# A change to a kernel

A Trainium2 kernel in Tile. Each change is traced through the code before it is run; then its result is given, and at the end why.

## The inputs

From the reference program:

~~~python
D_MODEL = 1024
BATCH = 1
SEQ = 512
DEPTH = 1
HEAD_DIM = 64
N_HEADS_A = 8
N_KV_A = 2
GQA_GROUP = N_HEADS_A // N_KV_A
N_HEADS_B = 8
WIDTH_A = N_HEADS_A * HEAD_DIM
WIDTH_B = N_HEADS_B * HEAD_DIM
KV_WIDTH_A = N_KV_A * HEAD_DIM
IN_WIDTH = WIDTH_A + 2 * KV_WIDTH_A + 3 * WIDTH_B
D_FF = 2816
CONV_WIDTH = 3
GRID_W = 64
ROPE_THETA = 10000.0
ROPE_AXIS_DIM = HEAD_DIM // 2
Q_BLOCK = 128
DIL_BLOCK = 64
DILATED_PATTERNS = ((128, 1), (512, 4), (2048, 16))
NORM_EPS = 1e-6
NEG_INF = -1e30
CTX_LEN = 256
EPS = 1e-6
MIX_WIDTH = D_MODEL
SSD_INNER = MIX_WIDTH // 2
SSD_HEAD_DIM = 64
SSD_HEADS = SSD_INNER // SSD_HEAD_DIM
SSD_GROUPS = 2
SSD_HEADS_PER_GROUP = SSD_HEADS // SSD_GROUPS
SSD_STATE = 128
CONV_WIDTH_2 = 5
CONV_DIM = SSD_INNER + 2 * SSD_GROUPS * SSD_STATE
CHUNK = 128
DT_MIN = 0.001
DT_MAX = 0.1
ATTN_WIDTH = MIX_WIDTH - SSD_INNER
ATTN_Q_HEADS = ATTN_WIDTH // HEAD_DIM
ATTN_KV_HEADS = 2
Q_PER_KV = ATTN_Q_HEADS // ATTN_KV_HEADS
WINDOW = 128
TOP_K = 2
def setup_inputs(seed=0):
    out = dict(first_inputs(seed))
    for name, value in second_inputs(seed + 1).items():
        if name != "x":
            out[name + "_2"] = value
    return out
def setup_inputs(seed=0):
    import zlib
    import numpy as np
    out = dict(_drawn_inputs(seed))
    spreads = {}
    factors = {'conv_b': 4.175,
     'ctx_2': 4.016,
     'b_ada_2': 3.927,
     'norm1_2': 8.0,
     'conv_b_2': 8.0,
     'd_skip_2': 200.0,
     'ssd_norm_2': 8.0,
     'attn_sinks_2': 8.0,
     'norm2_2': 7.364,
     'b_group_2': 8.0,
     'b_expert_2': 8.0,
     'norm_final_2': 23.6}
    for name, (base, spread) in spreads.items():
        noise = np.random.default_rng([zlib.crc32(name.encode()), seed]).standard_normal(out[name].shape)
        drawn = base * np.exp(spread * noise) if base else spread * noise
        out[name] = jnp.asarray(drawn.astype(out[name].dtype))
    for name, factor in factors.items():
        out[name] = (out[name] * factor).astype(out[name].dtype)
    return out
~~~

## The kernel

This version passes the check below. Parts that the changes do not touch are left out, as marked.

~~~python
from contextlib import ExitStack
import numpy as np
import concourse.bass as bass
import concourse.tile as tile
from concourse import mybir
from concourse.bass import ds
# ... lines 7 to 12 stand in the diff
PSUM = bass.MemoryType.PSUM
P = 128
T = 512
D = 1024
NT = T // P
# ... lines 18 to 21 left out
NCTX = 256
# ... lines 23 to 25 left out
NEG = -1e30
def _tables():
# ... lines 28 to 47 left out
    mask2 = np.where(dist <= 128, 0.0, NEG)
    iota256 = np.broadcast_to(np.arange(256)[None], (P, 256))
    slot = np.arange(16)[None] * P + p
    parts = {
        "ident": (p == j), "triF": (p <= j), "triB": (p >= j), "triS": (p < j), "triG": (p > j),
        "ones": np.ones((P, P)), "ca": tok(ca), "sa": tok(sa), "cb": tok(cb), "sb": tok(sb),
        "mask2": mask2, "iota256": iota256, "slot": slot,
# ... lines 55 to 58 left out
    off, at = {}, 0
# ... lines 60 to 65 left out
    bias = []
# ... lines 67 to 78 left out
    off, at = {}, 0
# ... lines 80 to 84 left out
_ROFF, _NR = _offsets(_ROW)
def _layout(i):
# ... lines 87 to 90 left out
    r = {"x": a["x"][0], "ctx": a["ctx_2"][0], "const": _CONST, "bias": _BIAS}
# ... lines 92 to 99 left out
    z, xbc, dt, q, k, v = np.split(w, np.cumsum([512, 1024, 16, 512, 128]), axis=1)
# ... lines 101 to 117 left out
    r["vec"] = np.concatenate([vec[n] for n, _ in _VEC], 1)
    b = a["b_ada_2"][0]
    row = {"qag": a["qa_norm_g"][_PERM], "kag": a["ka_norm_g"][_PERM], "dtb": a["dt_bias_2"].reshape(-1),
           "alog": a["a_log_2"].reshape(-1), "dskip": a["d_skip_2"].reshape(-1), "sink": a["attn_sinks_2"].reshape(-1),
           "rb": np.concatenate([a["b_group_2"][0], a["b_expert_2"][0]]),
# ... lines 123 to 128 stand in the diff
        self.dbg = dbg or {}
        self.n = 0
    def dump(self, name, ap):
        if name in self.dbg:
            self.nc.gpsimd.dma_start(self.dbg[name], ap)
    def name(self, s):
        self.n += 1
# ... lines 136 to 143 stand in the diff
    def v(self, name, i=None, n=1):
        o, w = _VOFF[name]
        return self.vec[:, o:o + w] if i is None else self.vec[:, o + i:o + i + n]
    def open_wp(self, es, wbufs, hbufs, **kw):
        self.wbufs, self.hbufs = wbufs, hbufs
        self.wp = self.pool(es, self.name("wp"), **kw)
    def evac(self, i):
        return False
    def wsplit(self, src, n):
        nc = self.nc
        raw = self.wp.tile([P, 1088], F32, tag="wraw", bufs=self.wbufs, name=self.name("wraw"))
        nc.sync.dma_start(raw[:, :n], src)
        h = self.wp.tile([P, 1088], F32R, tag="wh", bufs=self.hbufs, name=self.name("wh"))
        l = self.wp.tile([P, 1088], F32R, tag="wl", bufs=self.hbufs, name=self.name("wl"))
        nc.scalar.activation(h[:, :n], raw[:, :n], AF.Copy)
        nc.vector.tensor_tensor(l[:, :n], raw[:, :n], h[:, :n], ALU.subtract)
        return h, l
    def wraw(self, src, n):
        raw = self.wp.tile([P, 1088], F32, tag="wraw", bufs=self.wbufs, name=self.name("wraw"))
        self.nc.sync.dma_start(raw[:, :n], src)
        return raw
    def mm3(self, ps, lh, ll, rh, rl, first, last):
        mm = self.nc.tensor.matmul
        mm(ps, lh, rh, start=first, stop=False, skip_group_check=True)
        mm(ps, lh, rl, start=False, stop=False, skip_group_check=True)
        mm(ps, ll, rh, start=False, stop=last, skip_group_check=True)
    def rstd(self, ss, scale, n, pool):
        nc = self.nc
        v = pool.tile([P, 16], F32, tag="rs_v", bufs=3, name=self.name("rsv"))
        nc.vector.tensor_scalar(v[:, :n], ss, scale, EPS, op0=ALU.mult, op1=ALU.add)
# ... lines 174 to 176 left out
    def rownorm(self, xt, pool, junk):
        nc = self.nc
        ss = pool.tile([P, 16], F32, tag="rs_s", bufs=6, name=self.name("rss"))
        nc.scalar.activation(junk, xt, AF.Square, accum_out=ss[:, :1])
        return self.rstd(ss[:, :1], 1.0 / D, 1, pool)
    def rope(self, out, xin, cos, sin, nt, nh, pool):
# ... lines 183 to 186 left out
        for t in range(nt):
# ... lines 188 to 191 left out
            nc.vector.tensor_tensor(a1, xi, cos[:, t, None, :].to_broadcast([P, nh, 64]), ALU.mult)
            nc.gpsimd.tensor_tensor(a2[:, :, :32], xi[:, :, 32:], sin[:, t, None, :32].to_broadcast([P, nh, 32]), ALU.mult)
            nc.gpsimd.tensor_tensor(a2[:, :, 32:], xi[:, :, :32], sin[:, t, None, 32:].to_broadcast([P, nh, 32]), ALU.mult)
            nc.vector.tensor_tensor(out[:, t], a1, a2, ALU.add)
    def headnorm(self, out, psv, nt, nh, pool):
# ... lines 197 to 202 left out
        nc.vector.reduce_sum(out=ss[:, :g], in_=sq[:, :g * 64].rearrange("p (g d) -> p g d", d=64), axis=AX.X)
        r = self.rstd(ss[:, :g], 1.0 / 64, g, pool)
        for t in range(nt):
            nc.vector.tensor_tensor(out[:, t], psv[:, t], r[:, t * nh:(t + 1) * nh, None].to_broadcast([P, nh, 64]), ALU.mult)
    def transT(self, tok, c0, nt=NT, tag="tp"):
        ps = self.ps(tag)
        for t in range(nt):
            self.nc.tensor.transpose(ps[:, t * P:(t + 1) * P], tok[:, t, c0:c0 + P], self.c("ident"))
        return ps
    def stack(self, st, ps, e, n, scale):
        nc = self.nc
        src = ps[64 * e:64 * e + 64, :n]
        if isinstance(scale, float):
            nc.scalar.activation(st[0:64, :n], src, AF.Copy, scale=scale)
            s2 = scale
        else:
            nc.scalar.activation(st[0:64, :n], src, AF.Copy, scale=scale[64 * e:64 * e + 64])
            s2 = scale[0:64]
        nc.vector.scalar_tensor_tensor(st[64:128, :n], src, s2, st[0:64, :n], op0=ALU.mult, op1=ALU.subtract)
    def swap(self, st2, st, n):
        self.nc.gpsimd.tensor_copy(st2[0:64, :n], st[64:128, :n])
        self.nc.gpsimd.tensor_copy(st2[64:128, :n], st[0:64, :n])
# ... lines 225 to 231 stand in the diff
        nconst = _CONST.shape[1]
        self.const = cp.tile([P, nconst], F32, name="const")
        self.vec = cp.tile([P, _NV], F32, name="vec")
        self.row = cp.tile([P, _NR - 3 * D], F32, name="row")
        self.mhalf = cp.tile([P, 16], F32, name="mhalf")
# ... lines 237 to 240 left out
        self.qbg8 = cp.tile([P, 1], F32, name="qbg8")
    def setup2(self, pool):
# ... lines 243 to 246 left out
        nc.scalar.dma_start(self.row, A["row"][:, :_NR - 3 * D].to_broadcast([P, _NR - 3 * D]))
        for i, g in ((0, "qag"), (2, "kag")):
            o, _ = _ROFF[g]
# ... lines 250 to 252 left out
            nc.vector.tensor_tensor(self.tabs[:, i], ca, gr[:, None, :].to_broadcast([P, NT, 64]), ALU.mult)
            nc.vector.tensor_tensor(self.tabs[:, i + 1, :, :32], sa[:, :, :32], gr[:, None, 32:].to_broadcast([P, NT, 32]), ALU.mult)
            nc.vector.tensor_tensor(self.tabs[:, i + 1, :, 32:], sa[:, :, 32:], gr[:, None, :32].to_broadcast([P, NT, 32]), ALU.mult)
        nc.vector.tensor_scalar(self.tabs[:, 0:2], self.tabs[:, 0:2], 0.125, None, op0=ALU.mult)
        nc.vector.tensor_scalar(self.qbg8, self.v("qbg"), 0.125, None, op0=ALU.mult)
    def norm_transpose(self, src, nt, tp, H, L, scale, bias=None, F=None):
        nc = self.nc
        xn = []
        for t in range(nt):
# ... lines 262 to 264 left out
            xn.append(xh)
        w = nt * P
        for k in range(NK):
            ps = self.ps("tp")
            for t in range(nt):
                nc.tensor.transpose(ps[:, t * P:(t + 1) * P], xn[t][:, k * P:(k + 1) * P], self.c("ident"))
            if F is not None:
                nc.scalar.activation(F[:, k, :w], ps[:, :w], AF.Identity, scale=scale(k), bias=bias(k))
            elif bias is None:
                nc.scalar.activation(H[:, k, :w], ps[:, :w], AF.Copy, scale=scale(k))
                nc.vector.scalar_tensor_tensor(L[:, k, :w], ps[:, :w], scale(k), H[:, k, :w], op0=ALU.mult, op1=ALU.subtract)
# ... lines 276 to 295 left out
    def softmax(self, S_ps, pool, bias=None):
        nc = self.nc
        nm = pool.tile([P, 4], F32, tag="nm", bufs=4, name=self.name("nm"))
        pt = pool.tile([P, 512], F32, tag="pt", bufs=3, name=self.name("pt"))
# ... lines 300 to 306 left out
        nc.scalar.activation(pt, src, AF.Exp, bias=nm[:, 0:1], accum_out=nm[:, 2:3])
# ... lines 308 to 311 left out
        ps = self.ps("tp")
        for k in range(4):
            self.nc.tensor.transpose(ps[:, k * P:(k + 1) * P], pt[:, k * P:(k + 1) * P], self.c("ident"))
# ... lines 315 to 318 left out
    def attention(self, pool, getq, getk, getv, mH, mL, gain, bias=None):
# ... lines 320 to 323 left out
        for pr in range(4):
            qs, ks, bt = nxt
            o = self.ps("o")
            for qt in range(NT):
                if qt == 1 and pr < 3:
                    nxt = prep(pr + 1)
                PTs = []
                for e in range(2):
                    S = self.ps("s")
                    nc.tensor.matmul(S, qs[e][:, qt * P:(qt + 1) * P], ks[e][0], start=True, stop=False)
                    nc.tensor.matmul(S, qs[e][:, qt * P:(qt + 1) * P], ks[e][1], start=False, stop=True)
                    pt = self.softmax(S, pool, bt[e][:, 384 - P * qt:896 - P * qt] if bias else None)
                    PT = pool.tile([P, 512], F32, tag="PT", bufs=5, name=self.name("PT"))
# ... lines 337 to 366 left out
    def block1_attention(self, es):
# ... lines 368 to 373 left out
        with ExitStack() as e1:
# ... lines 375 to 389 left out
            st = self.pool(es, "st1")
# ... lines 391 to 422 left out
            kS = []
# ... lines 424 to 435 left out
                        a = st.tile([P, 512], F32R, tag="qs", bufs=4, name=self.name("qs"))
# ... lines 437 to 456 left out
        def bias(h):
            b = st.tile([P, 896], F32, tag="bias", bufs=4, name=self.name("bias"))
# ... lines 459 to 473 left out
    def ffn(self, es):
# ... lines 475 to 482 left out
        tp = self.pool(es, "fft")
        for lo, hi in ((0, 6), (6, 12), (12, 17), (17, 22)):
            gH, gL = [], []
            for i in range(lo, hi):
                uu = []
                for g in range(2):
# ... lines 489 to 497 left out
                    nc.scalar.activation(u, ps, AF.Identity, scale=cw[1], bias=self.v("cb", ch))
# ... lines 499 to 502 left out
                    uu.append(u)
# ... lines 504 to 506 left out
                nc.scalar.activation(h, uu[0], AF.Copy)
                nc.gpsimd.tensor_tensor(l, uu[0], h, op=ALU.subtract)
                gH.append(h)
                gL.append(l)
            nk = hi - lo
            for c in range(2):
                pss = [self.ps(g) for g in ("s", "s", "tp", "tp")]
                for k0 in range(0, nk, 2):
                    m = min(2, nk - k0)
                    wh, wl = [x[:, :m * 512].rearrange("p (k n) -> p k n", k=m) for x in self.wsplit(A["wd"][c][:, lo + k0:lo + k0 + m, :], m * 512)]
                    for t in range(NT):
                        for k in range(m):
                            kk = k0 + k
                            self.mm3(pss[t], gH[kk][:, t * P:(t + 1) * P], gL[kk][:, t * P:(t + 1) * P], wh[:, k, :], wl[:, k, :], kk == 0, kk == nk - 1)
# ... lines 521 to 524 left out
    def open2(self, es, es2):
        cp = self.cp2 = self.pool(es, "cp2", side="right")
        self.modT = cp.tile([P, 48, 2], F32, name="modT")
        self.g1b = cp.tile([P, D], F32, name="g1b")
        self.g2b = cp.tile([P, D], F32, name="g2b")
        self.aff = [cp.tile([P, 8], F32, name=f"aff{i}") for i in range(3)]
# ... lines 531 to 536 stand in the diff
        self.v2 = kv.tile([P, 6, P], F32, name="v2")
    def open_ctx(self, es):
        self.ap = self.pool(es, "adap", side="right")
        self.cA = self.pool(es, "ctxA", side="right")
        self.ces = es
# ... lines 542 to 545 left out
    def ada(self):
        nc, A, tp = self.nc, self.A, self.ap
        for t, n in ((self.g1b, "bg1"), (self.g2b, "bg2")):
            o, w = _ROFF[n]
            nc.scalar.dma_start(t, A["row"][:, o:o + w].to_broadcast([P, w]))
        nc.vector.tensor_scalar(self.cwh[:, :40], self.v("cw2"), 0.5, None, op0=ALU.mult)
# ... lines 552 to 557 stand in the diff
        nc.vector.scalar_tensor_tensor(sc, th, 1.0, self.v("cc"), op0=ALU.add, op1=ALU.mult)
        nc.vector.tensor_scalar(sc, sc, 0.5, None, op0=ALU.mult)
        s3 = sc.rearrange("p (k c) -> p k c", c=2)
        for r in range(3):
# ... lines 562 to 570 left out
            for j in range(4):
                nc.scalar.activation(mr[32 * j:32 * j + 2, :], ps[32 * j:32 * j + 2, :], AF.Copy)
            pt = self.ps("o")
            for b in range(4):
                nc.tensor.transpose(pt[:, b * P:(b + 1) * P], mr[:, b * P:(b + 1) * P], self.c("ident"))
            m = self.modT[:, r * 16:(r + 1) * 16, :]
            nc.vector.tensor_copy(m.rearrange("p (j b) c -> p b j c", j=4), pt.rearrange("p (b j q) -> p b j q", b=4, q=32)[:, :, :, :2])
            nc.vector.tensor_tensor(m, m, self.v("bada")[:, r * 16:(r + 1) * 16, None].to_broadcast([P, 16, 2]), ALU.add)
            if r > 0:
                g, j0 = (self.g1b, 0) if r == 1 else (self.g2b, 2)
                for j in range(2):
                    pb = self.ps("o")
                    q = 32 * (j0 + j)
                    nc.tensor.matmul(pb, self.c("ident")[:, q:q + 1].to_broadcast([P, P]), mr, start=True, stop=True)
                    o = g[:, j * 512:(j + 1) * 512]
                    nc.vector.tensor_tensor(o, pb, o, ALU.add)
            for i, (rr, blk, col, g) in enumerate(((0, 8, 0, "n1"), (0, 8, 1, "n1"), (2, 32, 0, "n2"))):
                if rr == r:
                    nc.vector.scalar_tensor_tensor(self.aff[i], self.modT[:, blk:blk + 8, col], 1.0, self.v(g), op0=ALU.add, op1=ALU.mult)
# ... lines 590 to 592 left out
    def rw(self, name):
        o, w = _ROFF[name]
        return self.row[:, o:o + w]
    def conv5(self, out, ps, ct, n, pool):
# ... lines 597 to 600 left out
        nc.scalar.activation(t[:, :n], ps, AF.Identity, scale=w(2), bias=self.cwh[:, 40 + ct:41 + ct])
# ... lines 602 to 609 left out
        k = [pool.tile([P, 64], F32, tag=f"sp{i}", bufs=1, name=self.name("sp"))[:, :n] for i in range(4)]
        e, s, s2, p = k
        nc.vector.scalar_tensor_tensor(e, z, -1.0, z, op0=ALU.mult, op1=ALU.max)
        nc.scalar.activation(e, e, AF.Exp, scale=-1.0)
# ... lines 614 to 623 left out
    def tok_layout(self, xsT, BT, xs_tok, B_tok, nch, tag="tp"):
# ... lines 625 to 628 left out
                nc.tensor.transpose(ps[:, i * P:(i + 1) * P], xsT[i][:, c * P:(c + 1) * P], self.c("ident"))
# ... lines 630 to 634 left out
                    nc.tensor.transpose(ps[:, (2 * c + g) * P:(2 * c + g + 1) * P], BT[:, g, (c0 + c) * P:(c0 + c + 1) * P], self.c("ident"))
            nc.vector.tensor_copy(B_tok[:, c0:c0 + 2, :].rearrange("p c n -> p (c n)"), ps)
    def decays(self, dt, nch, cp, tp, tag="tp"):
        nc = self.nc
        n = nch * 8
        nc.vector.tensor_tensor(dt, dt, self.rw("dtb")[:, None, :].to_broadcast([P, nch, 16]), ALU.add)
        self.softplus(dt.rearrange("p c h -> p (c h)"), nch * 16, tp)
        mk = lambda s: cp.tile([P, 2, nch, 8], F32, name=self.name(s))
        a, acs, eacs, etot, dec = mk("a"), mk("acs"), mk("eacs"), mk("etot"), mk("dec")
        eA = self.expA.rearrange("p (d h) -> p d h", d=2)
        dt4 = dt.rearrange("p c (d h) -> p d c h", d=2)
        for d in range(2):
            nc.vector.scalar_tensor_tensor(a[:, d], dt4[:, d], -1.0, eA[:, d, None, :].to_broadcast([P, nch, 8]), op0=ALU.mult, op1=ALU.mult)
        ps = self.ps(tag)
        af = a.rearrange("p d c h -> p d (c h)")
        nc.tensor.matmul(ps[:, 0:n], self.c("triF"), af[:, 0], start=True, stop=True)
        nc.tensor.matmul(ps[:, n:2 * n], self.c("triB"), af[:, 1], start=True, stop=True)
        nc.tensor.matmul(ps[:, 2 * n:4 * n], self.c("ones"), a.rearrange("p d c h -> p (d c h)"), start=True, stop=True)
        nc.tensor.matmul(ps[:, 4 * n:5 * n], self.c("triG"), af[:, 0], start=True, stop=True)
        nc.tensor.matmul(ps[:, 5 * n:6 * n], self.c("triS"), af[:, 1], start=True, stop=True)
        fl = lambda x: x.rearrange("p d c h -> p (d c h)")
        nc.vector.tensor_copy(fl(acs), ps[:, :2 * n])
        nc.scalar.activation(fl(eacs), fl(acs), AF.Exp)
        nc.scalar.activation(fl(etot), ps[:, 2 * n:4 * n], AF.Exp)
        nc.scalar.activation(fl(dec), ps[:, 4 * n:6 * n], AF.Exp)
        for d in range(2):
            nc.vector.tensor_tensor(dec[:, d], dec[:, d], dt4[:, d], ALU.mult)
        return a, acs, eacs, etot, dec
    def state(self, xs_tok, B_tok, dec, d, c, tp, tag="s"):
# ... lines 664 to 667 left out
        ps = self.ps(tag)
# ... lines 669 to 676 left out
    def context(self):
        nc, A, tp = self.nc, self.A, self.cA
        xsT = [tp.tile([P, NCTX], F32, name=f"cxs{i}") for i in range(4)]
        BT = tp.tile([P, 2, NCTX], F32, name="cBT")
        dt = tp.tile([P, 2, 16], F32, name="cdt")
        kt = tp.tile([P, 2, P], F32, name="ckt")
        with ExitStack() as e1:
# ... lines 684 to 701 left out
                            nc.tensor.transpose(ps[:, (2 * j + t) * P:(2 * j + t + 1) * P], xc[:, t, (k0 + j) * P:(k0 + j + 1) * P], self.c("ident"))
# ... lines 703 to 705 left out
            with ExitStack() as e2:
                t2 = self.pool(e2, "ctxv", side="right")
                for c in range(3):
                    ps = self.ps("o")
                    for half in range(2):
                        w = self.craw(A["w2"][c][:, 4 * half:4 * half + 4, :], 1024)[:, :1024].rearrange("p (k n) -> p k n", k=4)
                        for i in range(2):
                            for k in range(4):
                                kk = 4 * half + k
                                nc.tensor.matmul(ps[:, i * NCTX:(i + 1) * NCTX], w[:, k, i * P:(i + 1) * P], hcT[:, kk, :],
                                                 start=kk == 0 and i == 0, stop=kk == NK - 1, skip_group_check=True)
                    for i in range(2):
                        ct = 2 * c + i
                        self.conv5(xsT[ct] if ct < 4 else BT[:, ct - 4, :], ps[:, i * NCTX:(i + 1) * NCTX], ct, NCTX, t2)
                ws = [self.craw(A["w2k"][:, 4 * half:4 * half + 4, :], 1088).rearrange("p (k n) -> p k n", k=4) for half in range(2)]
                for t in range(2):
# ... lines 722 to 724 left out
                    nc.scalar.activation(kt[:, t, :], ps[:, :P], AF.Copy)
                    nc.scalar.activation(self.v2[:, 4 + t, :], ps[:, P:2 * P], AF.Copy)
                    nc.vector.tensor_copy(dt[:, t, :], ps[:, 2 * P:272])
        self.kstack2(self.transT(kt, 0, 2, "o"), 512, 256)
        with ExitStack() as e1:
            tp = self.pool(e1, "ctxC", side="right")
            xs_tok = tp.tile([P, 2, 512], F32, name="cxst")
            B_tok = tp.tile([P, 2, 256], F32, name="cBt")
            self.tok_layout(xsT, BT, xs_tok, B_tok, 2, "o")
            a, acs, eacs, etot, dec = self.decays(dt, 2, tp, tp, "o")
            for d, order in ((0, (0, 1)), (1, (1, 0))):
                h = self.h0[d]
                ps = self.state(xs_tok, B_tok, dec, d, order[0], tp, "o")
                nc.scalar.activation(h, ps, AF.Copy)
                ps = self.state(xs_tok, B_tok, dec, d, order[1], tp, "o")
                self.advance(h, h, etot, d, order[1], ps)
        for d in range(2):
            self.dump(f"h0{d}", self.h0[d])
    def kstack2(self, ps, o, n):
        nc = self.nc
        for e in range(2):
            a, b = self.kS[e]
            src = ps[64 * e:64 * e + 64, :n]
            nc.scalar.activation(a[0:64, o:o + n], src, AF.Copy)
            nc.vector.tensor_tensor(a[64:128, o:o + n], src, a[0:64, o:o + n], ALU.subtract)
            nc.gpsimd.tensor_copy(b[0:64, o:o + n], a[64:128, o:o + n])
            nc.gpsimd.tensor_copy(b[64:128, o:o + n], a[0:64, o:o + n])
    def block2_mix(self):
        nc, A = self.nc, self.A
# ... lines 754 to 760 stand in the diff
        qtok = sp.tile([P, NT, 512], F32, name="q2")
        dt = sp.tile([P, NT, 16], F32, name="dt2")
        with ExitStack() as e1:
            hp = self.pool(e1, "hx")
            hH = hp.tile([P, NK, T], F32R, name="hxH")
            hL = hp.tile([P, NK, T], F32R, name="hxL")
            with ExitStack() as e2:
                tp = self.pool(e2, "hxt")
# ... lines 769 to 774 stand in the diff
                    wh, wl = [x[:, :1024].rearrange("p (k n) -> p k n", k=4) for x in self.wsplit(A["w2"][c][:, 4 * half:4 * half + 4, :], 1024)]
                    for i in range(2):
# ... lines 777 to 779 left out
                for i in range(2):
                    ct = 2 * c + i
                    o = xsT[ct] if ct < 4 else BT[:, ct - 4, :] if ct < 6 else CT[:, ct - 6, :]
# ... lines 783 to 786 left out
            def kvdt(t, ps):
                kn = tp.tile([P, P], F32, tag="kn2", bufs=2, name=self.name("kn2"))
                nc.scalar.activation(kn, ps[:, :P], AF.Copy)
                nc.scalar.activation(self.v2[:, t, :], ps[:, P:2 * P], AF.Copy)
                nc.vector.tensor_copy(dt[:, t, :], ps[:, 2 * P:272])
                self.rope(kt[:, t:t + 1, :].rearrange("p t (h d) -> p t h d", d=64), kn.rearrange("p (t h d) -> p t h d", t=1, d=64),
                          cb[:, t:t + 1], sb[:, t:t + 1], 1, 2, tp)
# ... lines 794 to 800 stand in the diff
                    th = tp.tile([P, 512], F32, tag="cvt", bufs=2, name=self.name("zth"))
                    nc.scalar.activation(th, ps, AF.Tanh, scale=0.5)
                    nc.vector.scalar_tensor_tensor(sz[:, 2 * u:2 * u + 2, c * 256:(c + 1) * 256], th.rearrange("p (t n) -> p t n", t=2), 1.0,
                                                   ps.rearrange("p (t n) -> p t n", t=2), op0=ALU.add, op1=ALU.mult)
                return f
            def qf(c):
                def f(u, ps):
                    qn = tp.tile([P, 512], F32, tag="cv", bufs=2, name=self.name("qn2"))
                    nc.scalar.activation(qn, ps, AF.Copy)
# ... lines 810 to 816 left out
        self.wes.close()
        mes = ExitStack()
        mx = self.pool(mes, "mx2")
        self.mH = mx.tile([P, 8, T], F32R, name="m2H")
        self.mL = mx.tile([P, 8, T], F32R, name="m2L")
        with ExitStack() as e1:
# ... lines 823 to 830 stand in the diff
            for i in range(4):
                ps = self.ps("tp")
                for c in range(4):
                    nc.tensor.transpose(ps[:, c * P:(c + 1) * P], sz[:, c, i * P:(i + 1) * P], self.c("ident"))
                g = self.gsh[:, i:i + 1]
                nc.scalar.activation(self.mH[:, i, :], ps, AF.Copy, scale=g)
                nc.vector.scalar_tensor_tensor(self.mL[:, i, :], ps, g, self.mH[:, i, :], op0=ALU.mult, op1=ALU.subtract)
            self.dump("ssd", sz)
        es.close()
        self.es2.close()
        with ExitStack() as e1:
            self.open_wp(e1, 3, 2)
            tp = self.pool(e1, "op2t")
            for c in range(4):
                ws = [[x[:, :1024].rearrange("p (k n) -> p k n", k=4) for x in self.wsplit(A["wo2"][s, c], 1024)] for s in range(2)]
                for u in range(2):
                    ps = self.ps()
                    for j in range(2):
                        t = 2 * u + j
                        for k in range(8):
                            wh, wl = ws[k // 4]
                            self.mm3(ps[:, j * 256:(j + 1) * 256], self.mH[:, k, t * P:(t + 1) * P], self.mL[:, k, t * P:(t + 1) * P], wh[:, k % 4, :], wl[:, k % 4, :], k == 0, k == 7)
                    tmp = tp.tile([P, 512], F32, tag="tmp", bufs=2, name=self.name("tmp"))
                    o = self.xt[:, 2 * u:2 * u + 2, c * 256:(c + 1) * 256]
                    t3 = tmp.rearrange("p (t n) -> p t n", t=2)
                    nc.vector.tensor_tensor(t3, ps.rearrange("p (t n) -> p t n", t=2), self.g1b[:, None, c * 256:(c + 1) * 256].to_broadcast([P, 2, 256]), ALU.mult)
# ... lines 857 to 864 stand in the diff
            for d in range(2):
                c = n if d == 0 else 3 - n
# ... lines 867 to 877 stand in the diff
        q3 = lambda x: x.rearrange("p (h q) -> p h q", q=64)
        cs = slice(c * P, (c + 1) * P)
# ... lines 880 to 922 stand in the diff
        nc.scalar.activation(t3, sz[:, c, :], AF.Square, accum_out=ss[:, :1])
        r = self.rstd(ss[:, :1], 1.0 / 2048, 1, tp)
        nc.vector.tensor_scalar(sz[:, c, :], sz[:, c, :], r[:, :1], None, op0=ALU.mult)
    def q2stack(self, tp, qtok, pr):
        ps = self.transT(qtok, pr * P)
        r = []
        for e in range(2):
            q = tp.tile([P, T], F32R, tag="q2s", bufs=4, name=self.name("q2s"))
            self.stack(q, ps, e, T, 0.125)
            r.append(q)
        return r
# ... lines 934 to 986 stand in the diff
        self.xH = rp.tile([P, NT, D], F32R, name="xH")
        self.xL = rp.tile([P, NT, D], F32R, name="xL")
# ... lines 989 to 993 left out
        with ExitStack() as e1:
            tp = self.pool(e1, "rt", side="right")
# ... lines 996 to 999 left out
            for t in range(NT):
# ... lines 1001 to 1003 left out
                nc.scalar.activation(self.xH[:, t, :], xh, AF.Copy)
                nc.gpsimd.tensor_tensor(self.xL[:, t, :], xh, self.xH[:, t, :], op=ALU.subtract)
                xn.append(xh)
            for k in range(NK):
                ps = self.ps("tp")
                for t in range(NT):
                    nc.tensor.transpose(ps[:, t * P:(t + 1) * P], xn[t][:, k * P:(k + 1) * P], self.c("ident"))
                nc.scalar.activation(h2T[:, k, :], ps, AF.Identity, scale=self.aff[2][:, k:k + 1], bias=self.modT[:, 24 + k, 0:1])
# ... lines 1012 to 1022 left out
            TT(lg, ps[:, :144].rearrange("p (t e) -> p t e", t=NT), self.rw("rb")[:, None, :].to_broadcast([P, NT, 36]), ALU.add)
# ... lines 1024 to 1026 left out
            def first_max(src, n):
                m, eq, ix, oh = new(NT), new(NT, n), new(NT), new(NT, n)
                V.reduce_max(out=m, in_=src, axis=AX.X)
                TT(eq, src, m[:, :, None].to_broadcast([P, NT, n]), ALU.is_equal)
                STT(eq, eq, -64.0, io[:, None, :n].to_broadcast([P, NT, n]), op0=ALU.mult, op1=ALU.add)
                V.tensor_reduce(out=ix, in_=eq, axis=AX.X, op=ALU.min)
# ... lines 1033 to 1041 left out
            pr = new(NT, 4, 8)
# ... lines 1043 to 1047 left out
            m2, i2, _ = first_max(sel, 8)
# ... lines 1049 to 1059 left out
            E = new(2 * NT, 32)
# ... lines 1061 to 1067 left out
                nc.tensor.matmul(o, self.c("triS"), As[:, t], start=True, stop=t == 0)
# ... lines 1069 to 1077 left out
            cn, nb, c2 = new(32), new(32, 4), new(32)
# ... lines 1079 to 1105 left out
            for i, src in enumerate((self.dest, wk)):
                for k in range(2):
                    pt = self.ps("tp")
                    for t in range(NT):
                        nc.tensor.transpose(pt[:, t * P:(t + 1) * P], src[:, k, t:t + 1].to_broadcast([P, P]), self.c("ident"))
# ... lines 1111 to 1146 left out
        nc.scalar.activation(th, pg, AF.Tanh, scale=0.5)
        nc.vector.scalar_tensor_tensor(th, th, 1.0, pg, op0=ALU.add, op1=ALU.mult)
        nc.vector.tensor_tensor(th, pu, th, ALU.mult)
        ps = self.ps("tp")
        for f in range(4):
            nc.tensor.transpose(ps[:, f * P:(f + 1) * P], th[:, f * P:(f + 1) * P], self.c("ident"))
        at = tp.tile([P, 4, P], F32, tag="at", bufs=2, name=self.name("at"))
# ... lines 1154 to 1166 left out
                ps = self.ps("tp")
# ... lines 1168 to 1170 left out
    def open_mw(self, es):
        self.mbufs = 9
        self.mw = self.pool(es, "mwp", reuse_waits="tile")
# ... lines 1174 to 1211 left out
    def overflow(self):
        nc, tc, A = self.nc, self.tc, self.A
        with ExitStack() as e1:
# ... lines 1215 to 1218 left out
            nc.vector.tensor_scalar(slot, self.c("slot")[:, :1], float(NE * CAP), None, op0=ALU.add)
            n = nc.values_load(self.nov[0:1, :], min_val=0, max_val=16)
            with tc.For_i(0, n, 1) as i:
                e = nc.values_load(self.ovexp[0:1, ds(i, 1)], engines=[mybir.EngineType.SP], min_val=0, max_val=NE - 1)
                def wload(W, a, b):
                    w = tp.tile([P, 2048], F32, tag="ow", bufs=4, name=self.name("ow"))
                    nc.sync.dma_start(w, W[ds(e, 1), :, a:b, :].rearrange("a p k n -> p (a k n)"))
# ... lines 1226 to 1231 left out
                for W in (A["mg"], A["mu"]):
                    ps = self.ps()
                    for half in range(2):
                        w = wload(W, 4 * half, 4 * half + 4).rearrange("p (k n) -> p k n", k=4)
# ... lines 1236 to 1238 left out
                    gu.append(ps)
# ... lines 1240 to 1251 left out
    def final(self, es):
        nc, A = self.nc, self.A
        tp = self.pool(es, "fin")
        nf = tp.tile([P, D], F32, name="nfb")
        o, w = _ROFF["nf"]
        nc.scalar.dma_start(nf, A["row"][:, o:o + w].to_broadcast([P, w]))
# ... lines 1258 to 1260 left out
            nc.vector.scalar_tensor_tensor(y, self.xt[:, t, :], r[:, :1], nf, op0=ALU.mult, op1=ALU.mult)
            nc.sync.dma_start(self.out[t * P:(t + 1) * P, :], y)
    def run(self):
# ... lines 1264 to 1272 stand in the diff
                    self.ffn(e2)
# ... lines 1274 to 1279 stand in the diff
                self.route(e)
                self.moe()
                mes.close()
                self.overflow()
            with ExitStack() as e:
                self.final(e)
_INS = ["x", "ctx", "const", "bias", "vec", "row", "w1", "wo1", "wu", "wd", "wada", "w2", "w2k", "wo2", "wr", "mg", "mu", "md"]
# ... lines 1287 to 1297 left out
~~~

## The check

Each version is built for the chip and then run in the instruction-level simulator with its race detector on. The run must end, and the outputs must be finite and agree with the reference within bounds. A version can fail by a data race, a semaphore race, a deadlock, NaN or inf, wrong values, a read of memory that it has not written, or a refusal by the build. The simulator fills memory that was never written with NaN and refuses most reads of bytes that still belong to an earlier tile. Tile gives a tile its slot at its first write; tiles of one tag take their slots in the order in which the code first writes them, while other ready work may be reordered; a deadlock over slots is found when the kernel is built. The race detector takes semaphore waits and drains, with what follows from them, as order. Queue order serves between TensorE's matmuls and transposes, except in the row-tile case below; on another engine it does not order a compute instruction's write after an earlier compute instruction's read, whatever the distance. It also counts as data races, when nothing orders them, two engines on one PSUM bank and 32-partition quadrant, reads included; two matmuls from different row tiles of one tiling mode into one bank and quadrant; and two Pool instructions in which different Q7 cores both read or both write the same 16 partitions, the cores being counted from each operand's start partition. A wait on an engine's compute instruction covers its earlier compute instructions. Most reads of SBUF or PSUM bytes last written under another tensor's name are refused, padding included.

## Change 1, to the kernel above

~~~diff
--- before.py
+++ after.py
@@ -7,6 +7,7 @@
 F32 = mybir.dt.float32
 F32R = mybir.dt.float32r
 I32 = mybir.dt.int32
+BF16 = mybir.dt.bfloat16
 AF = mybir.ActivationFunctionType
 ALU = mybir.AluOpType
 AX = mybir.AxisListType
@@ -123,6 +124,7 @@
            "bg1": b[2 * D:3 * D], "bg2": b[5 * D:6 * D], "nf": a["norm_final_2"]}
     r["row"] = np.concatenate([row[n] for n, _ in _ROW])[None]
     return {k: c(v) for k, v in r.items()}
+PS1 = dict(mm=3, s=2, tp=2, o=1)
 class K:
     def __init__(self, tc, A, out, dbg=None):
         self.tc, self.nc, self.A, self.out = tc, tc.nc, A, out
@@ -136,8 +138,11 @@
         return f"{s}_{self.n}"
     def pool(self, es, name, bufs=1, **kw):
         return es.enter_context(self.tc.tile_pool(name=name, bufs=bufs, **kw))
+    def open_ps(self, es, **bufs):
+        self.psb = bufs
+        self.psp = self.pool(es, self.name("psp"), 1, space=PSUM)
     def ps(self, tag="mm"):
-        return self.psp.tile([P, 512], F32, tag=tag, bufs={"mm": 3, "s": 2, "tp": 2, "o": 1}[tag], name=self.name("ps"))
+        return self.psp.tile([P, 512], F32, tag=tag, bufs=self.psb[tag], name=self.name("ps"))
     def c(self, name):
         o, w = _COFF[name]
         return self.const[:, o:o + w]
@@ -225,7 +230,6 @@
     def setup(self, es):
         self.es = es
         nc, A = self.nc, self.A
-        self.psp = self.pool(es, "psp", 1, space=PSUM)
         cp = self.cp = self.pool(es, "cp")
         self.wes = ExitStack()
         self.open_wp(self.wes, 3, 2)
@@ -531,6 +535,9 @@
         self.cwh = cp.tile([P, 48], F32, name="cwh")
         self.gsh = cp.tile([P, 4], F32, name="gsh")
         self.expA = cp.tile([P, 16], F32, name="expA")
+        self.nsink = cp.tile([P, 8], F32, name="nsink")
+        self.identb = cp.tile([P, P], BF16, name="identb")
+        self.maskb = cp.tile([P, 2, P], BF16, name="maskb")
         kv = self.pool(es2, "kvp", side="right")
         self.h0 = [kv.tile([P, 512], F32, name=f"h0_{d}") for d in range(2)]
         self.kS = [[kv.tile([P, 768], F32R, name=f"k2_{e}_{i}") for i in range(2)] for e in range(2)]
@@ -552,6 +559,10 @@
         nc.vector.tensor_scalar(self.cwh[:, 40:], self.v("cb2"), 0.5, None, op0=ALU.mult)
         nc.vector.tensor_scalar(self.gsh, self.v("gs"), 0.5, None, op0=ALU.mult)
         nc.scalar.activation(self.expA, self.rw("alog"), AF.Exp)
+        nc.vector.tensor_scalar(self.nsink, self.rw("sink"), -1.0, None, op0=ALU.mult)
+        nc.vector.tensor_copy(self.identb, self.c("ident"))
+        for j in range(2):
+            nc.vector.tensor_copy(self.maskb[:, j], self.c("mask2")[:, 256 * j:256 * j + P])
         th = tp.tile([P, 16], F32, name="ath")
         sc = tp.tile([P, 16], F32, name="asc")
         nc.scalar.activation(th, self.v("cc"), AF.Tanh, scale=0.5)
@@ -754,7 +765,6 @@
         es = ExitStack()
         sp = self.pool(es, "ssdp", side="right")
         xs_tok = sp.tile([P, 4, 512], F32, name="xst")
-        B_tok = sp.tile([P, 4, 256], F32, name="Btk")
         BT = sp.tile([P, 2, T], F32, name="BT")
         CT = sp.tile([P, 2, T], F32, name="CT")
         sz = sp.tile([P, NT, 512], F32, name="sz")
@@ -769,6 +779,7 @@
                 self.norm_transpose(self.xt, NT, tp, hH, hL, lambda k: self.aff[0][:, k:k + 1], lambda k: self.modT[:, k, 0:1])
             tp = self.pool(e1, "in2t")
             xsT = [tp.tile([P, T], F32, name=f"xsT{i}") for i in range(4)]
+            B_tok = tp.tile([P, 4, 256], F32, name="Btk")
             for c in range(4):
                 pss = [self.ps() for _ in range(2)]
                 for half in range(2):
@@ -794,7 +805,7 @@
             self.inproj_tok(hH, hL, A["w2k"], kvdt, width=272)
             self.tok_layout(xsT, BT, xs_tok, B_tok, 4)
             hpool = self.pool(es, "ssdh", side="right")
-            st = self.ssd_states(hpool, xs_tok, B_tok, dt)
+            st = self.ssd_states(hpool, tp, xs_tok, B_tok, dt)
             self.kstack2(self.transT(kt, 0), 0, 512)
             def zf(c):
                 def f(u, ps):
@@ -823,8 +834,11 @@
             tp = self.pool(e1, "ssdt")
             ap = self.pool(e1, "at2")
             q0 = self.q2stack(ap, qtok, 0)
+            Z = self.ssd_seg(tp, 0, st[1])
             for i in range(4):
-                self.ssd_chunk(tp, i, st, xs_tok, BT, CT, sz, dt)
+                Z1 = self.ssd_seg(tp, i + 1, st[1]) if i < 3 else None
+                self.ssd_chunk(tp, i, st, Z, xs_tok, BT, CT, sz, dt)
+                Z = Z1
                 q1 = self.q2stack(ap, qtok, i + 1) if i < 3 else None
                 self.attention2(ap, i, q0)
                 q0 = q1
@@ -857,8 +871,8 @@
                     nc.vector.tensor_tensor(o, t3, o, ALU.add)
         mes.close()
         self.dump("x3", self.xt)
-    def ssd_states(self, tp, xs_tok, B_tok, dt):
-        a, acs, eacs, etot, dec = self.decays(dt, 4, tp, tp)
+    def ssd_states(self, cp, tp, xs_tok, B_tok, dt):
+        a, acs, eacs, etot, dec = self.decays(dt, 4, cp, tp)
         H = [[None] * 4, [None] * 4]
         h = [self.h0[0], self.h0[1]]
         for n in range(4):
@@ -867,11 +881,19 @@
                 H[d][c] = h[d]
                 if n < 3:
                     ps = self.state(xs_tok, B_tok, dec, d, c, tp)
-                    h2 = tp.tile([P, 512], F32, name=self.name("h"))
+                    h2 = cp.tile([P, 512], F32, name=self.name("h"))
                     self.advance(h2, h[d], etot, d, c, ps)
                     h[d] = h2
         return H, a, acs, eacs
-    def ssd_chunk(self, tp, c, st, xs_tok, BT, CT, sz, dt):
+    def ssd_seg(self, tp, c, a):
+        nc = self.nc
+        Z = []
+        for d, m in ((0, "triF"), (1, "triB")):
+            z = tp.tile([P, 8, P], F32, tag="Z", bufs=3, name=self.name("Z"))
+            nc.gpsimd.tensor_tensor(z, self.c(m)[:, None, :].to_broadcast([P, 8, P]), a[:, d, c, :, None].to_broadcast([P, 8, P]), op=ALU.mult)
+            Z.append(z.rearrange("p h i -> p (h i)"))
+        return Z
+    def ssd_chunk(self, tp, c, st, Z, xs_tok, BT, CT, sz, dt):
         nc = self.nc
         H, a, acs, eacs = st
         dsk = self.rw("dskip")
@@ -880,43 +902,39 @@
         pc = self.ps()
         for g in range(2):
             nc.tensor.matmul(pc[:, g * P:(g + 1) * P], BT[:, g, cs], CT[:, g, cs], start=True, stop=True)
-        cbm = tp.tile([P, 2, 2, P], F32, tag="cbm", bufs=2, name=self.name("cbm"))
+        cbm = tp.tile([P, 2, 2, P], F32, tag="cbm", bufs=1, name=self.name("cbm"))
         for d, m in ((0, "triF"), (1, "triB")):
             nc.vector.tensor_tensor(cbm[:, d], pc[:, :256].rearrange("p (g i) -> p g i", g=2), self.c(m)[:, None, :].to_broadcast([P, 2, P]), ALU.mult)
-        W = []
+        dx = []
+        for d in range(2):
+            x = tp.tile([P, 512], F32, tag="dx", bufs=2, name=self.name("dx"))
+            nc.gpsimd.tensor_tensor(q3(x), q3(xs_tok[:, c, :]), dt[:, c, 8 * d:8 * d + 8, None].to_broadcast([P, 8, 64]), op=ALU.mult)
+            dx.append(x)
+        t3 = tp.tile([P, 512], F32, tag="yd", bufs=2, name=self.name("yd"))
+        nc.gpsimd.tensor_tensor(q3(t3), q3(xs_tok[:, c, :]), dsk[:, :, None].to_broadcast([P, 8, 64]), op=ALU.mult)
+        W = [[None] * 2, [None] * 2]
         for g in range(2):
-            E = []
-            for d, m in ((0, "triF"), (1, "triB")):
-                pb = self.ps()
-                for r in range(4):
-                    h = 4 * g + r
-                    nc.tensor.matmul(pb[:, r * P:(r + 1) * P], a[:, d, c, h:h + 1].to_broadcast([P, P]), self.c(m), start=True, stop=True)
-                e = tp.tile([P, 512], F32, tag=f"E{d}", bufs=3 - d, name=self.name("E"))
-                for r in range(4):
-                    h = 4 * g + r
-                    nc.vector.tensor_scalar(e[:, r * P:(r + 1) * P], pb[:, r * P:(r + 1) * P], acs[:, d, c, h:h + 1], 0.0, op0=ALU.subtract, op1=ALU.min)
-                nc.scalar.activation(e, e, AF.Exp)
-                for r in range(4):
-                    h = 4 * g + r
-                    nc.vector.scalar_tensor_tensor(e[:, r * P:(r + 1) * P], e[:, r * P:(r + 1) * P], dt[:, c, 8 * d + h:8 * d + h + 1], cbm[:, d, g], op0=ALU.mult, op1=ALU.mult)
-                E.append(e)
-            nc.gpsimd.tensor_tensor(E[0], E[0], E[1], op=ALU.add)
-            W.append(E[0])
+            pb = self.ps()
+            for d, m in ((0, "triG"), (1, "triS")):
+                nc.tensor.matmul(pb, self.c(m), Z[d][:, g * 512:(g + 1) * 512], start=d == 0, stop=d == 1)
+            e = tp.tile([P, 512], F32, tag="E", bufs=2, name=self.name("E"))
+            nc.scalar.activation(e, pb, AF.Exp)
+            for d in range(2):
+                w = tp.tile([P, 512], F32, tag="W", bufs=4, name=self.name("W"))
+                nc.vector.tensor_tensor(w.rearrange("p (r i) -> p r i", r=4), e.rearrange("p (r i) -> p r i", r=4), cbm[:, d, g, None, :].to_broadcast([P, 4, P]), ALU.mult)
+                W[d][g] = w
         po = []
         for d in range(2):
             p2 = self.ps()
             for g in range(2):
                 nc.tensor.matmul(p2[:, g * 256:(g + 1) * 256], CT[:, g, cs], H[d][c][:, g * 256:(g + 1) * 256], start=True, stop=True)
-            t = tp.tile([P, 512], F32, tag=f"yo{d}", bufs=2, name=self.name("yo"))
+            t = tp.tile([P, 512], F32, tag="yo", bufs=2, name=self.name("yo"))
             nc.vector.tensor_tensor(q3(t), q3(p2), eacs[:, d, c, :, None].to_broadcast([P, 8, 64]), ALU.mult)
-            po.append(t)
-        t3 = tp.tile([P, 512], F32, tag="yd", bufs=2, name=self.name("yd"))
-        nc.gpsimd.tensor_tensor(q3(t3), q3(xs_tok[:, c, :]), dsk[:, :, None].to_broadcast([P, 8, 64]), op=ALU.mult)
-        nc.gpsimd.tensor_tensor(po[0], po[0], po[1], op=ALU.add)
-        nc.gpsimd.tensor_tensor(t3, t3, po[0], op=ALU.add)
+            nc.gpsimd.tensor_tensor(t3, t3, t, op=ALU.add)
         py = self.ps()
         for h in range(8):
-            nc.tensor.matmul(py[:, h * 64:(h + 1) * 64], W[h // 4][:, (h % 4) * P:(h % 4 + 1) * P], xs_tok[:, c, h * 64:(h + 1) * 64], start=True, stop=True)
+            for d in range(2):
+                nc.tensor.matmul(py[:, h * 64:(h + 1) * 64], W[d][h // 4][:, (h % 4) * P:(h % 4 + 1) * P], dx[d][:, h * 64:(h + 1) * 64], start=d == 0, stop=d == 1)
         nc.vector.tensor_tensor(t3, py, t3, ALU.add)
         nc.vector.tensor_tensor(sz[:, c, :], t3, sz[:, c, :], ALU.mult)
         ss = tp.tile([P, 16], F32, tag="rs_s", bufs=4, name=self.name("yss"))
@@ -934,53 +952,73 @@
     def attention2(self, tp, pr, qs2):
         nc = self.nc
         o = self.ps("o")
+        kv = (2 * pr) // 4
+        kS = self.kS[kv]
+        nm = tp.tile([P, 6, NT, 2], F32, tag="nm2", bufs=2, name=self.name("nm2"))
+        sk = self.nsink[:, 2 * pr:2 * pr + 2]
         for qt in range(NT):
             lo, hi = max(0, qt - 1), min(NT - 1, qt + 1)
             nk = hi - lo + 1
             n = nk * P
-            PTs = []
+            qs = [q[:, qt * P:(qt + 1) * P] for q in qs2]
+            if n == 256:
+                b = self.ps("s")
+                S1 = [b[:, :256], b[:, 256:]]
+            else:
+                S1 = [self.ps("s")[:, :n] for _ in range(2)]
             for e in range(2):
-                h = 2 * pr + e
-                kS = self.kS[h // 4]
-                qs = qs2[e][:, qt * P:(qt + 1) * P]
-                S1 = self.ps("s")
                 for i in range(2):
-                    nc.tensor.matmul(S1[:, :n], qs, kS[i][:, lo * P:(hi + 1) * P], start=i == 0, stop=i == 1)
-                S2 = self.ps("s")
+                    nc.tensor.matmul(S1[e], qs[e], kS[i][:, lo * P:(hi + 1) * P], start=i == 0, stop=False, skip_group_check=True)
+                ends = ([0] if qt > 0 else []) + ([1] if qt < NT - 1 else [])
+                for j in ends:
+                    nc.tensor.matmul(S1[e][:, (n - P) * j:(n - P) * j + P], self.identb, self.maskb[:, j], start=False, stop=j == ends[-1], skip_group_check=True)
+            S2 = self.ps("s")
+            for e in range(2):
                 for i in range(2):
-                    nc.tensor.matmul(S2[:, :256], qs, kS[i][:, 512:768], start=i == 0, stop=i == 1)
-                pt = tp.tile([P, 640], F32, tag="pt2", bufs=3, name=self.name("pt2"))
-                nm = tp.tile([P, 8], F32, tag="nm2", bufs=4, name=self.name("nm2"))
-                m0 = (lo - qt + 1) * P
-                nc.vector.tensor_tensor_reduce(out=pt[:, :n], in0=S1[:, :n], in1=self.c("mask2")[:, m0:m0 + n], scale=1.0, scalar=-3e38,
-                                               op0=ALU.add, op1=ALU.max, accum_out=nm[:, 0:1])
-                nc.vector.reduce_max(out=nm[:, 1:2], in_=S2[:, :256], axis=AX.X)
-                sk = self.rw("sink")[:, h:h + 1]
-                nc.vector.tensor_scalar(nm[:, 2:3], nm[:, 0:1], nm[:, 1:2], sk, op0=ALU.max, op1=ALU.max)
-                nc.vector.tensor_scalar(nm[:, 2:3], nm[:, 2:3], -1.0, None, op0=ALU.mult)
-                nc.scalar.activation(pt[:, n:n + 256], S2[:, :256], AF.Exp, bias=nm[:, 2:3], accum_out=nm[:, 4:5])
-                nc.scalar.activation(pt[:, :n], pt[:, :n], AF.Exp, bias=nm[:, 2:3], accum_out=nm[:, 3:4])
-                nc.scalar.activation(nm[:, 5:6], sk, AF.Exp, bias=nm[:, 2:3])
-                nc.vector.tensor_scalar(nm[:, 6:7], nm[:, 3:4], nm[:, 4:5], nm[:, 5:6], op0=ALU.add, op1=ALU.add)
-                nc.vector.reciprocal(nm[:, 7:8], nm[:, 6:7])
-                nc.vector.tensor_scalar(pt[:, :n + 256], pt[:, :n + 256], nm[:, 7:8], None, op0=ALU.mult)
-                PT = tp.tile([P, 640], F32, tag="PT2", bufs=5, name=self.name("PT2"))
-                nb = nk + 2
-                for b0, b1 in ((0, 3), (3, nb)) if nb == 5 else ((0, 4),):
-                    p1 = self.ps("tp")
-                    for i in range(b0, b1):
-                        nc.tensor.transpose(p1[:, (i - b0) * P:(i - b0 + 1) * P], pt[:, i * P:(i + 1) * P], self.c("ident"))
+                    nc.tensor.matmul(S2[:, 256 * e:256 * e + 256], qs[e], kS[i][:, 512:768], start=i == 0, stop=i == 1)
+            if n == 256:
+                nc.vector.reduce_max(out=nm[:, 0, qt], in_=b.rearrange("p (e k) -> p e k", e=2), axis=AX.X, negate=True)
+            else:
+                for e in range(2):
+                    nc.vector.reduce_max(out=nm[:, 0, qt, e:e + 1], in_=S1[e], axis=AX.X, negate=True)
+            nc.vector.reduce_max(out=nm[:, 1, qt], in_=S2.rearrange("p (e k) -> p e k", e=2), axis=AX.X, negate=True)
+            nc.vector.tensor_tensor(nm[:, 0, qt], nm[:, 0, qt], sk, ALU.min)
+            nc.vector.tensor_tensor(nm[:, 2, qt], nm[:, 0, qt], nm[:, 1, qt], ALU.min)
+            nb = nk + 2
+            pt = tp.tile([P, 1280], F32, tag="pt2", bufs=2, name=self.name("pt2"))
+            for e in range(2):
+                p1 = pt[:, e * nb * P:(e + 1) * nb * P]
+                nc.scalar.activation(p1[:, :n], S1[e], AF.Exp, bias=nm[:, 2, qt, e:e + 1], accum_out=nm[:, 3, qt, e:e + 1])
+                nc.scalar.activation(p1[:, n:], S2[:, 256 * e:256 * e + 256], AF.Exp, bias=nm[:, 2, qt, e:e + 1], accum_out=nm[:, 4, qt, e:e + 1])
+            PT = tp.tile([P, 1280], F32, tag="PT2", bufs=2, name=self.name("PT2"))
+            for j, b0 in enumerate(range(0, 2 * nb, 4)):
+                b1 = min(b0 + 4, 2 * nb)
+                p1 = self.ps("tp")
+                for i in range(b0, b1):
+                    nc.tensor.transpose(p1[:, (i - b0) * P:(i - b0 + 1) * P], pt[:, i * P:(i + 1) * P], self.c("ident"))
+                if j == 1:
+                    nc.vector.tensor_copy(PT[:, b0 * P:b1 * P], p1[:, :(b1 - b0) * P])
+                else:
                     nc.scalar.activation(PT[:, b0 * P:b1 * P], p1[:, :(b1 - b0) * P], AF.Copy)
-                PTs.append(PT)
-            nb = nk + 2
-            for i in range(nb):
-                blk = lo + i if i < nk else 4 + i - nk
-                for e in range(2):
-                    kv = (2 * pr + e) // 4
-                    nc.tensor.matmul(o[64 * e:64 * e + 64, qt * P:(qt + 1) * P], self.v2[:, blk, 64 * kv:64 * kv + 64], PTs[e][:, i * P:(i + 1) * P],
-                                     start=i == 0, stop=i == nb - 1, skip_group_check=True)
-        nc.scalar.activation(self.mH[:, 4 + pr, :], o, AF.Copy)
-        nc.vector.tensor_tensor(self.mL[:, 4 + pr, :], o, self.mH[:, 4 + pr, :], ALU.subtract)
+            for e in range(2):
+                for i in range(nb):
+                    blk = lo + i if i < nk else 4 + i - nk
+                    j = e * nb + i
+                    nc.tensor.matmul(o[:, qt * P + 64 * e:qt * P + 64 * e + 64], PT[:, j * P:(j + 1) * P], self.v2[:, blk, 64 * kv:64 * kv + 64],
+                                     start=i == 0, stop=i == nb - 1)
+        nc.vector.tensor_tensor(nm[:, 0], nm[:, 2], sk[:, None, :].to_broadcast([P, NT, 2]), ALU.subtract)
+        nc.scalar.activation(nm[:, 5], nm[:, 0], AF.Exp)
+        nc.vector.tensor_tensor(nm[:, 3], nm[:, 3], nm[:, 4], ALU.add)
+        nc.vector.tensor_tensor(nm[:, 3], nm[:, 3], nm[:, 5], ALU.add)
+        nc.vector.reciprocal(nm[:, 3], nm[:, 3])
+        on = tp.tile([P, 512], F32, tag="on2", bufs=1, name=self.name("on2"))
+        g3 = lambda x: x.rearrange("p (g d) -> p g d", d=64)
+        nc.vector.tensor_tensor(g3(on), g3(o), nm[:, 3].rearrange("p t e -> p (t e)")[:, :, None].to_broadcast([P, 8, 64]), ALU.mult)
+        ps = self.ps("tp")
+        for t in range(NT):
+            nc.tensor.transpose(ps[:, t * P:(t + 1) * P], on[:, t * P:(t + 1) * P], self.c("ident"))
+        nc.scalar.activation(self.mH[:, 4 + pr, :], ps, AF.Copy)
+        nc.vector.tensor_tensor(self.mL[:, 4 + pr, :], ps, self.mH[:, 4 + pr, :], ALU.subtract)
     def route(self, es):
         nc, A = self.nc, self.A
         rp = self.rp = self.pool(es, "rp", side="right")
@@ -1264,9 +1302,12 @@
         with ExitStack() as es:
             self.setup(es)
             with ExitStack() as e:
+                self.open_ps(e, **PS1)
                 self.block1_attention(e)
             self.es2 = ExitStack()
             self.open2(es, self.es2)
+            pes = ExitStack()
+            self.open_ps(pes, mm=3, s=2, tp=2, o=1)
             with ExitStack() as e:
                 self.open_ctx(e)
                 with ExitStack() as e2:
@@ -1274,6 +1315,7 @@
                 self.ada()
                 self.context()
             self.block2_mix()
+            es.enter_context(pes)
             with ExitStack() as e:
                 mes = ExitStack()
                 self.open_mw(mes)
~~~

### Trace

1. Hunks in order.
 - BF16 alias added.
 - `PS1` dict and `open_ps`: PSUM buffer counts now come from `self.psb`, and the pool no longer opens in `setup`.
 - `open2` adds `nsink` [P,8] F32, `identb` [P,128] BF16 and `maskb` [P,2,128] BF16. `ada` fills them.
 - `B_tok` moves from `ssdp` to `in2t`. `ssd_states` takes two pools.
 - `ssd_seg` is new, tag `Z`, bufs 3, prefetched one chunk ahead.
 - `ssd_chunk`: one exponent bank per g, tags `E`, `W`, `dx`, `yo`, `yd`, and `cbm` at bufs 1. `py` accumulates over d.
 - `attention2`: both heads per qt, tag `s` for scores, bf16 mask matmuls, `pt2`/`PT2` of 1280 columns, `nm2` [P,6,4,2], `on2`, and normalisation at the end.
 - `run`: PSUM pool for block 1 with `PS1`, then a second one with mm=3, s=2, tp=2, o=1.

2. PSUM pools. `PS1` is 3+2+2+1 = 8 banks, closed with `e` after `block1_attention`. The second pool is also 8 banks of 2 KiB, which is all of the 16 KiB per partition. `pes` is entered into `es` after `block2_mix`, so later users (`route`, `moe`) still find it open. Both fit, since they are never open together.

3. New constants. `nsink` is read in `attention2` and written in `ada` from `self.rw("sink")`, width 8. `identb` and `maskb` are written by VectorE in `ada`, under their own names. `maskb[:, j]` takes mask2 columns 0:128 and 256:384, the previous and next blocks. The middle block has distance at most 127, so its mask is zero. -1e30 is finite in bf16. No unwritten read arises here.

4. `B_tok` lifetime. It is written by `tok_layout` and read by `self.state` inside `ssd_states`, both inside the `e1` block where `in2t` is open. The new `H` tiles, `a`, `acs` and `eacs` stay in `ssdh`, allocated through `cp`; the first `H` of each direction is `h0`, from `kvp`. Of what `ssd_states` makes, later chunks read only those. Nothing outlives its pool.

5. Segment sums. Is adding both directions into one bank right? d=0: triG (p>j) times a[p]·triF (p<=i) gives the sum over j<p<=i, non-zero only for i>j. d=1: triS (p<j) with triB (p>=i) gives the sum over i<=p<j, non-zero only for i<j. The supports are disjoint, so `e` holds each exponential on its own triangle and 1 on the diagonal, and `cbm[:, d]` selects. This equals the old acs[i]-acs[j]. dt moves from W into `dx`, indexed by the same row j. The values agree.

6. Z slots. Before chunk 0, Z(0) has two tiles in slots 0 and 1. Z(1)[0] takes slot 2 and Z(1)[1] waits for Z(0)[0]. Can chunk 0 release it while GpSimd waits at that write? Readers of Z(0)[0] are the `pb` matmuls for g=0 and g=1. Their banks: `pc`, `pb0`, `pb1` are three `mm` tiles in three slots, and none needs `dx`. So both matmuls run and slot 0 frees. Middle trip, chunk 1: Z(2)[1] waits for Z(1)[0]. Chunk 0's `p2` and `py` banks empty through GpSimd and VectorE work that comes earlier in the code, so chunk 1's `pc` and `pb` get slots. Chunk 3 prefetches nothing. No cycle.

7. Rest of the chunk. `W` has 4 tiles and 4 slots, `dx` 2 and 2, and `yo` 2. `cbm` with one slot waits for the previous chunk's W products, which do not need the new one. In `py`, each h opens with start and closes at d=1 before the next h. The next start clears bits but not data, as the Trainium skill's PSUM page states, so finished columns survive. GpSimd operands are all SBUF.

8. `attention2`, qt=0: lo=0, hi=1, n=256. `b = self.ps("s")` is one tile and `S2` the second. Two tiles in two slots. The mask goes to columns 128:256 with j=1, the next block. Head 1's start comes after head 0's last matmul in the bank. Exps read `S1[e]` and `S2`, then both are released. This trip completes.

9. qt=1: lo=0, hi=2, nk=3, n=384. The else branch runs: `S1 = [self.ps("s")[:, :n] for _ in range(2)]`, two tiles of tag `s`, both written by matmuls before `S2`. Then `S2 = self.ps("s")`, a third. `self.psb["s"]` is 2 from `self.open_ps(pes, mm=3, s=2, tp=2, o=1)`. So the first write of `S2` needs `S1[0]` or `S1[1]` released.

10. Does `S1[0]` get released without `S2`? Its readers are `reduce_max(out=nm[:, 0, qt, e:e + 1], in_=S1[e]...)` and `activation(p1[:, :n], S1[e], AF.Exp, bias=nm[:, 2, qt, e:e + 1], ...)`. The bias comes from `tensor_tensor(nm[:, 2, qt], nm[:, 0, qt], nm[:, 1, qt], ALU.min)`, and `nm[:, 1, qt]` comes from `reduce_max(... in_=S2...)`. So:
 - the `S2` matmul waits for the release of `S1[0]` or `S1[1]`;
 - the release of `S1[0]` waits for the exp of `S1[0]`;
 - the exp waits for `nm[:, 2, 1]`, which waits for `S2`.
 The cycle closes. `S1[1]` is held the same way by its own exp.

11. Could reordering avoid it? Tiles of one tag are first written in code order, so `S2` is third whatever else moves. qt=0's two tiles being free changes nothing, because qt=1 alone needs three at once. The old code held `S1` and `S2` of one head, two tiles. The new code holds three with the count unchanged.

12. Remaining places. `pt2` and `PT2` need one tile each per qt out of two. Context columns 512:768 and blocks 4, 5 of `v2` match. The output is now token-major: `PT` stationary, `v2` 64 columns moving, into `o[:, qt*P+64e]`, then transposed, which gives head e on partitions 64e. Denominator: exp(nm2 + sink) = exp(sink - max), correct. SBUF: `ssdt` grows from about 26 to 38 KiB and `at2` by about 2 KiB, while `B_tok` and scratch leave. The left-out allocations prevent a total, so a space refusal stays possible but unshown.

13. Weighing. The slot cycle at qt=1 of the first `attention2` call is certain on every schedule, and should appear as the kernel is built. A lack of SBUF is the only rival. Race and value checks give no finding. The forecast is a deadlock over the two `s` banks.

Verdict before the run: it deadlocks (chance of passing: 3 in 100).

### Result

The version deadlocked.

~~~text
DeadlockException: Deadlock detected!
Tile ps_1351_8038 (needed by I-8039, InstMatmult from kernel.py::978) is waiting for a slot of tag 's' of pool 'psp_612' (bufs=2); all of that tag's slots are held by ps_1349_8028, ps_1350_8029.
Tile wh_1558_9191 (needed by I-9193, InstActivation from kernel.py::163) is waiting for a slot of tag 'wh' of pool 'wp_1546' (bufs=2); all of that tag's slots are held by wh_1548_9075, wh_1551_9081.
Tile wraw_1570_9311 (needed by I-9312, InstDMACopy from kernel.py::160) is waiting for a slot of tag 'wraw' of pool 'wp_1546' (bufs=3); all of that tag's slots are held by wraw_1557_9189, wraw_1560_9195, wraw_1567_9305.
If the tiles on a line above must be live at the same time, raise bufs= for their tag or give some of them another tag.
  line 1336, in kernel: with tile.TileContext(nc, schedule_with_timeline_sim=True) as tc:
~~~

## Trying a fix

Steps 9 to 11 found this: ps_1349_8028 and ps_1350_8029 are the two S1 tiles of qt=1, ps_1351_8038 is S2, and tag 's' of psp_612 has bufs=2. The wh and wraw lines are output weights waiting behind it. S2 needs a bank outside tag s.

~~~diff
--- before.py
+++ after.py
@@ -973,5 +973,5 @@
                 for j in ends:
                     nc.tensor.matmul(S1[e][:, (n - P) * j:(n - P) * j + P], self.identb, self.maskb[:, j], start=False, stop=j == ends[-1], skip_group_check=True)
-            S2 = self.ps("s")
+            S2 = self.ps()
             for e in range(2):
                 for i in range(2):
~~~

S1 now takes at most the two s banks and S2 one of three mm banks, so both maxima precede the exps that free them. The pool stays at eight banks, and left-out users keep their counts. The new coupling runs one way: S2 waits for the chunk's earlier mm tiles, and the next chunk's pc and pb wait for exps that need nothing of that chunk. A hidden fault in the rewritten arithmetic remains the main risk. Chance of passing: 88 in 100.

The patched version passed the check.

The run confirms that `S2 = self.ps()` removes the deadlock and keeps the rest of change 1; the patched version was not run on a chip. The patch cures the fault. `S2` now shares three `mm` slots with `ssd_chunk`. "S2 needs a bank outside tag s" is too strong: a third `s` slot would break this cycle too. The pool line could give `mm=2, s=3`, which was not run, and left-out users of `mm` bear on it.

## Why change 1 failed

Tiles of one tag that must be live together need as many slots in that tag; the message offers more `bufs` or another tag. Before the change each head held one `S1` and one `S2`, two tiles in all. The `tensor_tensor_reduce` into `pt` was the only reader of `S1` and did not need `S2`, and the exp over `S2` released `S2`, so neither release waited for a third tile. That protected these lines.

On a chip. The build stops while the instructions are being ordered, so no program exists and nothing reaches a chip.

The trace in hindsight. The forecast of 3 in 100 was right, and steps 9 and 10 decided it. The recounts agree: 3+2+2+1 = 8 banks, `ssdt` 26624 to 38912 bytes without the small statistics tiles, and `at2` about 2 KiB larger. Step 12 left the SBUF total open because allocations are left out. The patched version keeps those buffers, so its build settles that they fit. It also keeps the `Z` prefetch before `ssd_chunk`, so its pass bears out step 6: that order does not deadlock.

To carry over. When a change makes the last read of one tile depend on results from other tiles of its tag, count for each branch how many of them must be live before the first can be released, and compare that with the tag's `bufs`.
